# A change to a kernel

A Trainium2 kernel in Tile. Each change is traced through the code before it is run; then its result is given, and at the end why.

## The inputs

From the reference program:

~~~python
D_MODEL = 1024
BATCH = 1
SEQ = 256
DEPTH = 1
PLE_DIM = 256
EPS = 1e-6
SSD_HEADS = 16
SSD_HEAD_DIM = 64
SSD_INNER = SSD_HEADS * SSD_HEAD_DIM
SSD_GROUPS = 2
SSD_STATE = 64
SSD_CONV = 4
SSD_CHUNK = 128
SSD_CONV_CH = SSD_INNER + 2 * SSD_GROUPS * SSD_STATE
ATT_HEADS = 16
ATT_HEAD_DIM = 64
ATT_INNER = ATT_HEADS * ATT_HEAD_DIM
MOBA_BLOCK = 256
MOBA_TOPK = 3
MOBA_QCHUNK = 16
ROPE_THETA = 10000.0
IN_SPLITS = (SSD_INNER, SSD_CONV_CH, SSD_HEADS, ATT_INNER, ATT_INNER, ATT_INNER, D_MODEL, D_MODEL)
IN_WIDTH = 7440
N_GROUPS = 4
EXPERTS_PER_GROUP = 8
TOPK_IN_GROUP = 2
D_EXPERT = 256
kernel_name = "hybrid_ssd_moba_hiermoe_block"
~~~

The reference program's inputs, by name, type and shape:

~~~text
x: float32 [1, 256, 1024]
p: float32 [1, 1, 256, 256]
positions: int32 [1, 256]
attn_norm_w: float32 [1, 1024]
w_in: float32 [1, 1024, 7440]
conv_w: float32 [1, 4, 1280]
conv_b: float32 [1, 1280]
dt_bias: float32 [1, 16]
a_log: float32 [1, 16]
d_skip: float32 [1, 16]
ssd_norm_w: float32 [1, 1024]
w_ssd_out: float32 [1, 1024, 1024]
w_attn_out: float32 [1, 1024, 1024]
w_out: float32 [1, 1024, 1024]
moe_norm_w: float32 [1, 1024]
w_router_group: float32 [1, 1024, 4]
b_router_group: float32 [1, 4]
w_router_expert: float32 [1, 1024, 32]
b_router_expert: float32 [1, 32]
w_exp_gate: float32 [1, 4, 8, 1024, 256]
w_exp_up: float32 [1, 4, 8, 1024, 256]
w_exp_down: float32 [1, 4, 8, 256, 1024]
ple_norm_w: float32 [1, 1024]
w_ple: float32 [1, 256, 1024]
w_ple_gate: float32 [1, 1024, 1024]
final_norm_w: float32 [1024]
~~~

## The kernel

This version passes the check below. Parts that the changes do not touch are left out, as marked.

~~~python
from collections import deque
import numpy as np
import concourse.bass as bass
import concourse.tile as tile
from concourse import mybir
from concourse.bass import ds
F32 = mybir.dt.float32
F32R = mybir.dt.float32r
BF16 = mybir.dt.bfloat16
I32 = mybir.dt.int32
U32 = mybir.dt.uint32
AF = mybir.ActivationFunctionType
OP = mybir.AluOpType
AX = mybir.AxisListType
ET = mybir.EngineType
PSUM = bass.MemoryType.PSUM
DRAM = bass.MemoryType.DRAM
P = 128
D = 1024
S = 256
NT = S // P
NK = D // P
NE = 32
CAP = 32
PREFETCH = {171: 5, 100: 2, 170: 1, 130: 3, 108: 1, 155: 5}
SPLIT_AHEAD = 2
SPLIT_UNTIL = 56
LOAD_AHEAD = 4
LOAD_UNTIL = 26
NPRE = 22
FIRST = 1
SCORES_FIRST = 200
NT1 = ((6, 0), (7, 0))
OUT_ACT = 384
GU_ORDER = {(7, 1): ((0, 1, 2), (3,))}
EARLY_SPLITS = 5
SPLIT_FIRST = 260
PLE_AT = 72
EMBED_AT = 6
MAXOV = 16
EPS = 1e-6
NPAGE = 24
NQUART = 4
BIG = -1.0e30
MAGIC = 12582912.0
IN_CHUNKS = (
# ... lines 47 to 52 left out
def columns(widths):
    at, o = {}, 0
    for n, w in widths:
        at[n] = (o, w)
        o += w
    return at, o
CST, CSTW = columns((("slot1", 32), ("io32", 32), ("gid", 32), ("io16", 16), ("eid", 1), ("r32", 8)))
PAR, PARW = columns((("mnw", 8), ("pnw", 8), ("br", 36), ("even", 8)))
EARLY, EARLYW = columns((("triu", 128), ("zero", 128), ("cmask", 128), ("ones", 128), ("invf", 32),
                         ("cw", 40), ("cb", 10), ("snw", 8), ("dskip", 8), ("alog", 16), ("dtb", 16)))
CSAW = EARLY["cw"][0]
def two_over_pi_parts():
# ... lines 65 to 69 left out
    for _ in range(6):
# ... lines 71 to 74 left out
        e -= 11
    return parts
def split_row_blocks(w, cols):
    out = []
    for c0, cw in cols:
        for h in range(2):
            out.append(w[h * 512:(h + 1) * 512, c0:c0 + cw].reshape(4, P, cw).transpose(1, 0, 2).reshape(-1))
    return np.concatenate(out)
def rows_apart(w):
    e, r, c = w.shape
    return np.ascontiguousarray(w.reshape(e, r // P, P, c).transpose(0, 2, 1, 3)).reshape(e, r, c)
def feature_cols(v):
    return v.reshape(-1, P).T
def lay_out(a):
    half = [(0, 512), (512, 512)]
    c = np.zeros((P, CSTW), np.float32)
    ca = np.zeros((P, CSAW), np.float32)
    i = np.arange(P)
    def put(n, v):
        m, d = (CST, c) if n in CST else (EARLY, ca)
        d[:, m[n][0]:m[n][0] + m[n][1]] = v
    put("triu", i[:, None] <= i[None, :])
    put("ones", 1.0)
    put("cmask", np.where(i[None, :] <= i[:, None], 0.0, BIG))
    put("invf", 10000.0 ** (-np.arange(32) / 32))
    put("slot1", np.arange(1, 33))
    put("io32", np.arange(32))
    put("gid", np.arange(32) // 8)
    put("io16", np.arange(16))
    put("eid", i[:, None])
    put("r32", CAP * np.arange(1, 9))
    f = lambda n: np.asarray(a[n])[0]
    every = lambda v: np.broadcast_to(v, (P, len(v)))
    par = np.concatenate([
        feature_cols(f("moe_norm_w")),
        feature_cols(f("ple_norm_w")),
        every(np.concatenate([f("b_router_group"), f("b_router_expert")])),
        np.zeros((P, 8), np.float32),
    ], axis=1)
    par1 = np.concatenate([
        np.concatenate([feature_cols(f("conv_w")[t]) for t in range(4)], axis=1),
        feature_cols(f("conv_b")),
        feature_cols(f("ssd_norm_w")),
        feature_cols(np.repeat(f("d_skip"), 64)),
        every(f("a_log")),
        every(f("dt_bias")),
    ], axis=1)
    wr = np.concatenate([f("w_router_group"), f("w_router_expert")], axis=1)
    return {
        "ident": np.eye(P, dtype=np.float32),
        "cst": c,
        "rank_c": np.concatenate([i[:, None] < i[None, :], np.ones((P, P))], axis=1).astype(mybir.dt.np(BF16)),
        "csa": ca,
        "par": np.ascontiguousarray(par),
        "par1": np.ascontiguousarray(par1),
        "x": np.asarray(a["x"])[0],
        "p": np.asarray(a["p"])[0, 0],
        "pos": np.ascontiguousarray(np.asarray(a["positions"])[0].reshape(NT, P).T),
        "anw": f("attn_norm_w")[None],
        "fnw": np.asarray(a["final_norm_w"])[None],
        "wr": np.ascontiguousarray(wr.reshape(NK, P, 36).transpose(1, 0, 2)),
        "w_in": split_row_blocks(f("w_in"), [(c0, cw) for _, c0, cw in IN_CHUNKS]),
        "w_so": split_row_blocks(f("w_ssd_out"), half),
        "w_ao": split_row_blocks(f("w_attn_out"), half),
        "w_o": split_row_blocks(f("w_out"), half),
        "w_pg": split_row_blocks(f("w_ple_gate"), half),
        "w_ple": f("w_ple"),
        "w_g": rows_apart(f("w_exp_gate").reshape(NE, D, 256)),
        "w_u": rows_apart(f("w_exp_up").reshape(NE, D, 256)),
        "w_d": rows_apart(f("w_exp_down").reshape(NE, 256, D)),
    }
def build(tc, nc, A, out):
    from contextlib import ExitStack
    with ExitStack() as ctx:
        ctx.enter_context(tc.manual_schedule(engines={ET.SP}))
        emit(ctx, tc, nc, A, out)
def emit(ctx, tc, nc, A, out):
    V, SC, PE, G, SP = nc.vector, nc.scalar, nc.tensor, nc.gpsimd, nc.sync
    kp = ctx.enter_context(tc.tile_pool(name="keep", bufs=1))
    sm = ctx.enter_context(tc.tile_pool(name="small", bufs=2))
    pgp = ctx.enter_context(tc.tile_pool(name="pages", bufs=NPAGE))
    qp = ctx.enter_context(tc.tile_pool(name="quarter", bufs=NQUART))
    psp = ctx.enter_context(tc.tile_pool(name="psum", bufs=1, space=PSUM))
    drp = ctx.enter_context(tc.tile_pool(name="dram", bufs=1, space=DRAM))
    def pg(shape, name, dt=F32):
        return pgp.tile([P] + shape, dt, tag="pg", name=name)
    def qt(shape, name, dt=F32):
        return qp.tile([P] + shape, dt, tag="qt", name=name)
    def acc(name, n=2):
        return [psp.tile([P, 512], F32, tag="acc", name=f"{name}_{i}", bufs=4) for i in range(n)]
    def ps1(shape, name, parts=P, dt=F32):
        return psp.tile([parts] + shape, dt, tag="s", name=name, bufs=2)
    def ps2(shape, name, parts=P, dt=F32):
        return psp.tile([parts] + shape, dt, tag="pt", name=name, bufs=1)
    def ps3(shape, name, parts=P):
        return psp.tile([parts] + shape, F32, tag="o", name=name, bufs=1)
    mm = lambda o, l, r, start, stop: PE.matmul(o, l, r, start=start, stop=stop, skip_group_check=True)
    def mmh(o, l, r, start, stop):
        with tc.high_priority(offset=FIRST):
            mm(o, l, r, start, stop)
    def late(f):
        return lambda *a, **k: tc.keep_in_program_order(f(*a, **k))
    cst = kp.tile([P, CSTW], F32, name="cst")
    par = kp.tile([P, PARW], F32, name="par")
    C = lambda n: cst[:, CST[n][0]:CST[n][0] + CST[n][1]]
    R = lambda n: par[:, PAR[n][0]:PAR[n][0] + PAR[n][1]]
    x_sb = pg([NT, D], "x_sb")
    early = pg([2048], "early")
    E_ = lambda n: early[:, EARLY[n][0]:EARLY[n][0] + EARLY[n][1]]
    eo = [EARLYW]
    def et(shape, parts=P):
        n = int(np.prod(shape))
        a = early[0:parts, eo[0]:eo[0] + n]
        eo[0] += n
        assert eo[0] <= 2048
        if len(shape) == 1:
            return a
        names = "abcd"[:len(shape)]
        return a.rearrange(f"p ({' '.join(names)}) -> p {' '.join(names)}", **dict(zip(names, shape)))
    xn = pg([NT, D], "xn")
    spread = lambda n: bass.AP(tensor=A[n].tensor, offset=A[n].offset, ap=[[0, P], [1, D]])
    ident = kp.tile([P, P], F32, name="ident")
# ... lines 197 to 215 left out
    def w_load(b):
        n, h, src, off, cw = blocks[b]
        t = pg([4, cw], f"wr{b}")
        raws[b] = t
        tf = t.rearrange("p k c -> p (k c)")
        for o, n in ((0, 2 * cw), (2 * cw, 2 * cw)) if b == 0 else ((0, 4 * cw),):
            SP.dma_start(tf[:, o:o + n], bass.AP(tensor=A[src].tensor, offset=A[src].offset + off + o,
                                                 ap=[[4 * cw, P], [1, n]]))
            if b == 0 and o == 0:
                SP.dma_start(x_sb[:, 1, :], A["x"][P:2 * P, :])
    def split(hi, lo, raw, pieces, scales=None):
        n = raw.shape[1]
        if scales is not None:
            for i in range(n):
                sc = scales[:, i:i + 1]
                SC.activation(hi[:, i], raw[:, i], AF.Copy, scale=sc)
                V.scalar_tensor_tensor(lo[:, i], raw[:, i], sc, hi[:, i].bitcast(F32), op0=OP.mult, op1=OP.subtract)
            return
        st = n // pieces
        for i in range(pieces):
            split_rows(hi, lo, raw, slice(i * st, (i + 1) * st))
    def split_rows(hi, lo, raw, s):
        SC.copy(hi[:, s], raw[:, s])
        V.tensor_tensor(lo[:, s], raw[:, s], hi[:, s].bitcast(F32), op=OP.subtract)
    def w_split(b):
        cw = blocks[b][4]
        his[b], los[b] = pg([4, cw], f"wh{b}", F32R), pg([4, cw], f"wl{b}", F32R)
        with tc.high_priority(offset=SPLIT_FIRST if b > 2 else 1):
            split(his[b], los[b], raws.pop(b), 2)
    w_load(0)
    w_load(1)
    pos_i = kp.tile([P, NT], I32, name="pos_i")
    SP.dma_start(pos_i, A["pos"])
    rank_c = kp.tile([P, 2 * P], BF16, name="rank_c")
# ... lines 250 to 254 left out
    mhalf = kp.tile([P, 4], F32, name="mhalf")
    G.memset(mhalf, -0.5)
    def rms_inv(ss, n, scale, eps, name, E=V):
        v = sm.tile([P, n], F32, name="v" + name, tag="rv")
        r = sm.tile([P, n], F32, name="r" + name, tag="rr")
        E.tensor_scalar(v, ss, scale, eps, op0=OP.mult, op1=OP.add)
        G.tensor_tensor(r, v, mhalf[:, 0:n], op=OP.pow)
        return r
    hT_hi, hT_lo = pg([NK, S], "hT_hi", F32R), pg([NK, S], "hT_lo", F32R)
    inv1 = {}
    def norm_factor(t):
        if t == 0:
            ss = sm.tile([P, 2], F32, name="ss0")
# ... lines 268 to 270 left out
            tot = sm.tile([P, 1], F32, name="tot0")
            V.tensor_tensor(tot, ss[:, 0:1], ss[:, 1:2], op=OP.add)
        else:
# ... lines 274 to 276 left out
            tot = sm.tile([P, 1], F32, name="tot1")
            SC.activation(pg([D], "sq1"), x_sb[:, t, :], AF.Square, accum_out=tot)
        inv1[t] = rms_inv(tot, 1, 1.0 / D, EPS, f"a{t}")
    def norm_scale(t):
        for j in range(2):
            s = slice(512 * j, 512 * j + 512)
            if t:
                SC.activation(xn[:, t, s], xn[:, t, s], AF.Copy, scale=inv1[t])
            else:
                V.scalar_tensor_tensor(xn[:, t, s], x_sb[:, t, s], inv1[t], anb[:, s], op0=OP.mult, op1=OP.mult)
    def norm_transpose(t, j, between=lambda: None):
        ts_ = slice(t * P, (t + 1) * P)
        pt = ps1([4, P], f"hTp{t}{j}")
        for k4 in range(4):
            k = 4 * j + k4
            PE.transpose(pt[:, k4, :], xn[:, t, k * P:(k + 1) * P], ident)
        between()
        ks = slice(4 * j, 4 * j + 4)
        SC.copy(hT_hi[:, ks, ts_], pt)
        V.tensor_tensor(hT_lo[:, ks, ts_], pt, hT_hi[:, ks, ts_].bitcast(F32), op=OP.subtract)
    start = tc.manual_schedule(engines={ET.PE, ET.Activation, ET.DVE})
    start.__enter__()
    def row_splits(b):
        his[b], los[b] = (pg([4, blocks[b][4]], f"w{i}{b}", F32R) for i in "hl")
        rows = iter(range(4))
        def some_rows():
            i = next(rows)
            split_rows(his[b], los[b], raws[b], slice(i, i + 1))
            if i == 3:
                raws.pop(b)
        return some_rows
# ... lines 308 to 316 left out
    CW = lambda tap, f: cwh[:, tap * 10 + f:tap * 10 + f + 1]
    CB = lambda f: cwh[:, 40 + f:41 + f]
    trig = {}
    def emit_trig():
        W = NT * 32
# ... lines 322 to 327 left out
        posf = sm.tile([P, NT], F32, name="posf", tag="posf")
# ... lines 329 to 336 left out
        V.tensor_scalar(rd, pr, MAGIC, MAGIC, op0=OP.add, op1=OP.subtract)
        V.tensor_tensor(pr, pr, rd, op=OP.subtract)
# ... lines 339 to 341 left out
        V.tensor_scalar(r2, q, MAGIC, MAGIC, op0=OP.add, op1=OP.subtract)
        V.tensor_tensor(q, q, r2, op=OP.subtract)
# ... lines 344 to 346 left out
        for i, dst in enumerate((cs, sn)):
# ... lines 348 to 351 left out
    T = {}
# ... lines 353 to 394 left out
    def ensure(b, ahead=None):
        if ahead is None:
            ahead = SPLIT_AHEAD if b < SPLIT_UNTIL else 1
        while splitted[0] <= min(b + ahead, len(blocks) - 1):
            while loaded[0] <= min(splitted[0] + (LOAD_AHEAD if b < LOAD_UNTIL else 1), len(blocks) - 1):
                w_load(loaded[0])
                loaded[0] += 1
            w_split(splitted[0])
            splitted[0] += 1
    def conv_silu(ps, raw, u, f0, nf, name):
        for i in range(nf // 2):
            SC.copy(raw[:, 2 * i:2 * i + 2], ps[i])
        for f in range(nf):
            SC.activation(u[:, f, :], ps[f // 2][:, f % 2, :], AF.Identity, scale=CW(3, f0 + f), bias=CB(f0 + f))
        for f in range(nf):
            for d in (1, 2, 3):
                V.scalar_tensor_tensor(u[:, f, d:S], raw[:, f, 0:S - d], CW(3 - d, f0 + f), u[:, f, d:S],
                                       op0=OP.mult, op1=OP.add)
        SC.activation(raw, u, AF.Tanh)
        V.scalar_tensor_tensor(u, raw, 1.0, u, op0=OP.add, op1=OP.mult)
    def ev_bc():
        ssd_s = pg([4, 512], "ssd_s")
        T["ssd_s"] = ssd_s
        raw = ssd_s[:, 0].rearrange("p (f s) -> p f s", f=2)
        T["bc"] = ssd_s[:, 1].rearrange("p (f s) -> p f s", f=2)
        conv_silu(T.pop("ps_bc"), raw, T["bc"], 8, 2, "bc")
    def ev_x(c):
        if c == 0:
            T["xraw"] = pg([NK, S], "xraw")
            T["xs"] = pg([NK, S], "xsT")
        s = slice(4 * c, 4 * c + 4)
        conv_silu(T.pop(f"ps_x{c}"), T["xraw"][:, s], T["xs"][:, s], 4 * c, 4, f"x{c}")
        if c == 1:
            T.pop("xraw")
# ... lines 429 to 446 left out
    def ev_z(c):
        ps = T.pop(f"ps_z{c}")
        if c == 0:
            T["gz"] = pg([NK, S], "gz")
        for i in range(2):
            g = T["gz"][:, 4 * c + 2 * i:4 * c + 2 * i + 2]
            SC.activation(g, ps[i], AF.Tanh, scale=0.5)
            V.scalar_tensor_tensor(g, g, 1.0, ps[i], op0=OP.add, op1=OP.mult)
    def ev_g(n, c):
        ps = T.pop(f"ps_{n}{c}")
        if c == 0:
            T["t" + n] = pg([NK, S], "t" + n)
        for i in range(2):
            SC.activation(T["t" + n][:, 4 * c + 2 * i:4 * c + 2 * i + 2], ps[i], AF.Tanh, scale=0.5)
# ... lines 461 to 466 left out
        SC.activation(u, ab, AF.Exp, scale=-1.0)
        V.tensor_scalar(d, u, 2.0, None, op0=OP.add)
        V.reciprocal(d, d)
        V.tensor_tensor(s, u, d, op=OP.mult)
        V.tensor_tensor(z, s, s, op=OP.mult)
# ... lines 472 to 474 left out
        V.scalar_tensor_tensor(q, q, 2.0, s, op0=OP.add, op1=OP.mult)
# ... lines 476 to 482 left out
    def ssd():
# ... lines 484 to 501 left out
        scr = drp.tile([16, NT, P], F32, name="scr")
        SP.dma_start(scr, acT)
        LT = []
# ... lines 505 to 534 left out
        XC = pg([NT, D], "XC")
# ... lines 536 to 557 left out
        for _ in range(4):
# ... lines 559 to 579 left out
    def ssd_norm():
# ... lines 581 to 591 left out
        sc_ = sm.tile([P, 4], F32, name="ssqc", bufs=1)
        V.tensor_copy(sc_.rearrange("p (g t) -> p g t", g=2), pss[:, :, :, 0])
        inv = rms_inv(sc_, 4, 1.0 / 512, 4 * EPS, "ssd")
        for _ in range(3):
# ... lines 596 to 612 left out
        dst = pg([NK, S], f"rT{w}")
# ... lines 614 to 634 left out
    def attention():
# ... lines 636 to 638 left out
        def scores(f):
# ... lines 640 to 649 left out
            m, nm, su = (sm.tile([P, 4], F32, name=f"{n}{f}", tag=n, bufs=3) for n in ("m", "nm", "su"))
# ... lines 651 to 667 left out
        def trans(h):
            pt = ps2([3, P], f"eT{h}")
            for j in range(3):
                PE.transpose(pt[:, j, :], ex[h][:, j * P:(j + 1) * P], ident)
            (SC.copy if h % 2 else V.tensor_copy)(ex[h].rearrange("p (a b) -> p a b", a=3), pt)
        def pv(f):
            o = ps3([S], f"o{f}")
            for j in range(2):
                for hh in (1, 0):
                    h = 2 * f + hh
                    r = (0, S) if j == 0 else (S, 3 * P)
                    i = mm(o[64 * hh:64 * hh + 64, j * P:S], v[:, j, 64 * h:64 * h + 64], ex[h][:, r[0]:r[1]],
                           j == 0, j == 1)
                    if (j, hh) != (0, 1):
                        tc.keep_in_program_order(i)
            del ex[2 * f], ex[2 * f + 1]
            SC.copy(OT_hi[:, f, :], o)
            V.tensor_tensor(OT_lo[:, f, :], o, OT_hi[:, f, :].bitcast(F32), op=OP.subtract)
        for f in range(9):
# ... lines 687 to 697 left out
        T["OT_hi"], T["OT_lo"] = OT_hi, OT_lo
    EW = {}
    PG_ORDER = [(0, 0), (0, 1), (1, 0), (1, 1)]
    pgraw, tail = [], {}
    nload = [0]
    def expert_load(e, w):
        if w == "d":
            t = pg([2, D], f"wd{e}")
            SP.dma_start(t, A["w_d"][e].rearrange("(p c) d -> p c d", c=2))
        else:
            t = pg([NK, 256], f"w{w}{e}")
            SP.dma_start(t, A["w_" + w][e].rearrange("(p k) f -> p k f", k=NK))
        EW[w, e] = t
    def ple_load():
        tail["wple"] = pg([2, D], "wple")
        SP.dma_start(tail["wple"], A["w_ple"].rearrange("(k p) d -> p k d", p=P))
    def rows_load():
        page = pg([D + 2 * NT * 256], "rows")
        tail["pin"] = page[:, 0:NT * 256].rearrange("p (t f) -> p t f", t=NT)
        SP.dma_start(tail["pin"], A["p"].rearrange("(t p) f -> p t f", p=P))
        tail["fnw"] = page[:, NT * 256:NT * 256 + D]
        tail["pT"] = page[:, NT * 256 + D:].rearrange("p (k s) -> p k s", k=2)
        SP.dma_start(tail["fnw"], spread("fnw"))
    def ple_gate_load(kh, c):
        raw = pg([4, 512], f"pgr{kh}{c}")
        SP.dma_start(raw.rearrange("p k c -> p (k c)"),
                     bass.AP(tensor=A["w_pg"].tensor, offset=A["w_pg"].offset + (2 * c + kh) * P * 2048,
                             ap=[[2048, P], [1, 2048]]))
        pgraw.append(raw)
    queue = deque((expert_load, 4 * q + j, w) for q in range(NE // 4) for w in "gud" for j in range(4))
    queue.insert(PLE_AT, (ple_load,))
    queue.insert(PLE_AT, (rows_load,))
    queue.extend((ple_gate_load, kh, c) for kh, c in PG_ORDER)
    def prefetch(n):
        for _ in range(min(n, len(queue))):
            f, *a = queue.popleft()
            f(*a)
            nload[0] += 1
    sides = deque()
    def step(n=1):
        for _ in range(n):
            while sides:
                try:
                    next(sides[0])
                    break
                except StopIteration:
                    sides.popleft()
    step_no = [0]
    PRE = PREFETCH
    def tick():
        step()
        step_no[0] += 1
        prefetch(PRE.get(step_no[0], 0))
    def run(gen):
        for _ in gen:
            tick()
    b = 0
    T["dtv"] = kp.tile([P, NT, 16], F32, name="dtv")
# ... lines 756 to 817 left out
    V.tensor_tensor(wrw[:, :, 0:36], wrw[:, :, 0:36], R("mnw")[:, :, None].to_broadcast([P, NK, 36]), op=OP.mult)
# ... lines 819 to 842 left out
    lg = kp.tile([P, NT, 40], F32, name="lg")
    G.memset(lg[:, :, 4:8], BIG)
    mk = kp.tile([P, NT, NE], BF16, name="mk")
    comb = kp.tile([P, NT, NE], F32, name="comb")
    rk1 = kp.tile([P, NT, NE], F32, name="rk1")
    fac = kp.tile([P, NT, 2], F32, name="fac")
    nov_i = kp.tile([1, 1], I32, name="nov")
    def tn(shape, name, dt=F32, bufs=2):
        return sm.tile([P] + shape, dt, name=name, tag=name.rstrip("01"), bufs=bufs)
    half = lambda c: slice(512 * c, 512 * c + 512)
    ssm = [kp.tile([P, 2 + t], F32, name=f"ssm{t}") for t in range(NT)]
    xmT, plg, invm, top = {}, {}, {}, {}
    def x_mid(t, a, n):
        s = slice(a, a + n)
        V.scalar_tensor_tensor(x_sb[:, t, s], psos[t, a][:, 0:n], 0.5, x_sb[:, t, s],
                               op0=OP.mult, op1=OP.add)
    def x_square(t, a, n, i):
        SC.activation(qt([n], f"sqm{t}{i}"), x_sb[:, t, a:a + n], AF.Square, accum_out=ssm[t][:, i:i + 1])
    def x_trans(t, k0, n):
        pt = ps1([n, P], f"xmT{t}{k0}")
        for i in range(n):
            PE.transpose(pt[:, i, :], x_sb[:, t, (k0 + i) * P:(k0 + i + 1) * P], ident)
        xT = qt([n, P], f"xmTs{t}{k0}")
        SC.copy(xT, pt)
        for i in range(n):
            xmT[t, k0 + i] = xT[:, i]
    def x_logits(t, ks):
        if ks[0] == 0:
            plg[t] = (ps2 if t else ps3)([64], f"plg{t}")
        for k in ks:
            mm(plg[t], xmT.pop((t, k)), wrw[:, k, :], k == 0, k == NK - 1)
    def x_inv(t):
        sst = tn([1], f"sst{t}")
        V.tensor_reduce(sst, ssm[t], axis=AX.X, op=OP.add)
        invm[t] = rms_inv(sst, 1, 1.0 / D, EPS, f"m{t}")
    def x_fac(t):
        V.tensor_scalar(fac[:, t, 0:1], invm[t], 0.5, None, op0=OP.mult)
        V.scalar_tensor_tensor(fac[:, t, 1:2], invm[t], 0.5, invm[t], op0=OP.mult, op1=OP.mult)
# ... lines 881 to 904 left out
    def rank(t):
        prk = (ps2 if t else ps3)([NE], f"prk{t}")
        if t:
            mm(prk, onesb, mk[:, 0, :], True, False)
        mm(prk, trisb, mk[:, t, :], t == 0, True)
        V.scalar_tensor_tensor(rk1[:, t, :], prk, 1.0, mk[:, t, :], op0=OP.add, op1=OP.mult)
    def combine(t):
        g8, e8, oh1, oh2 = top[t]
        ng = tn([1], f"ng{t}")
        V.tensor_scalar(ng, g8[:, 0:1], -1.0, None, op0=OP.mult)
        d2 = tn([1], f"dd{t}")
        V.tensor_tensor(d2, e8[:, 1:2], e8[:, 0:1], op=OP.subtract)
        ge, gs = tn([4], f"ge{t}"), tn([1], f"gs{t}")
        SC.activation(ge, lg[:, t, 0:4], AF.Exp, bias=ng, accum_out=gs)
        SC.activation(d2, d2, AF.Exp)
        yield
        V.tensor_tensor(oh2, mk[:, t, :], oh1, op=OP.subtract)
        yield
        x_fac(t)
        yield
        V.scalar_tensor_tensor(gs, d2, 1.0, gs, op0=OP.add, op1=OP.mult)
        yield
        V.reciprocal(gs, gs)
        V.scalar_tensor_tensor(oh2, oh2, d2, oh1, op0=OP.mult, op1=OP.add)
        yield
        V.tensor_scalar(comb[:, t, :], oh2, gs, None, op0=OP.mult)
    def weave(*gens):
        gens = list(gens)
        while gens:
            for g in list(gens):
                try:
                    next(g)
                except StopIteration:
                    gens.remove(g)
    def count_rounds():
# ... lines 940 to 949 left out
        for _ in range(4):
            yield
        V.tensor_reduce(total, pm, axis=AX.X, op=OP.add)
        yield
        V.tensor_copy(nov_i, total)
        yield
    def select(sel, q, t):
        V.tensor_tensor(sel[:, t], rk1[:, t, 4 * q:4 * q + 4, None].to_broadcast([P, 4, CAP]),
                        C("slot1")[:, None, :].to_broadcast([P, 4, CAP]), op=OP.is_equal)
    def new_sel(q):
        return sm.tile([P, NT, 4, CAP], F32, name=f"sel{q}", tag="sel", bufs=2)
    def flat(sel, t):
        return sel[:, t].rearrange("p e c -> p (e c)")
    def gather_tiles(n, name):
        return [a[:, 0:4 * n].rearrange("p (k n) -> p k n", k=4) for a in acc("gat" + name)]
    def gather_mm(pgts, t, rhs):
        for k in range(NK):
            mm(pgts[k // 4][:, k % 4, :], x_sb[:, t, k * P:(k + 1) * P], rhs, t + k % 4 == 0, t == NT - 1)
    def gather_out(dst, pgts, ks, E):
        k, n = ks[0], len(ks)
        o = pgts[k // 4][:, k % 4:k % 4 + n]
        if E is V:
            V.tensor_tensor(dst[:, k:k + n, :], o, R("mnw")[:, k:k + n, None].to_broadcast(list(o.shape)), op=OP.mult)
        else:
            for i in range(n):
                SC.activation(dst[:, k + i, :], o[:, i], AF.Copy, scale=R("mnw")[:, k + i:k + i + 1])
    hTg = {}
    middle = tc.manual_schedule(engines={ET.PE, ET.Activation, ET.DVE, ET.Pool})
    middle.__enter__()
    ensure(b + 2), ensure(b + 3)
    out_proj(1, 0, 0, 512, range(4))
    x_mid(0, 0, 512)
# ... lines 982 to 990 left out
    out_proj(1, 1, 0, 512, (2, 3))
    his.pop(b + 2), los.pop(b + 2)
    x_logits(0, range(8))
    x_mid(1, 0, 512)
    x_square(1, 0, 512, 0)
    first = choose(0)
    for _ in range(5):
# ... lines 998 to 1005 left out
    out_proj(1, 1, 768, 256, (2, 3))
    his.pop(b + 3), los.pop(b + 3)
    mT = None
    x_mid(1, 768, 256)
# ... lines 1010 to 1014 left out
    x_logits(1, range(3, 8))
    sel = new_sel(0)
    select(sel, 0, 0)
    weave(choose(1))
    pgts = gather_tiles(P, "0")
    gather_mm(pgts, 0, flat(sel, 0))
    rank(1)
    select(sel, 0, 1)
    hT0 = pg([NK, 256], "hTg0")
    gather_mm(pgts, 1, flat(sel, 1))
    weave(combine(0))
    for k in (0, 4):
        gather_out(hT0[:, :, 0:P], pgts, (k, k + 1), V)
        gather_out(hT0[:, :, 0:P], pgts, (k + 2, k + 3), SC)
    hTg[0], hTg["page"] = (hT0[:, :, 0:P], sel), hT0
    weave(combine(1))
    prefetch(NPRE - nload[0])
    middle.__exit__(None, None, None)
    for _ in count_rounds():
        pass
    pgts = psos = wrw = None
    def gather(dst, rhs_of, n, name, E=V):
        pgts = gather_tiles(n, name)
        for t in range(NT):
            gather_mm(pgts, t, rhs_of(t))
        gather_out(dst, pgts, range(4), V)
        gather_out(dst, pgts, range(4, 8), E)
    def gather_quad(q):
        if q % 2 == 0:
            hTg["page"] = pg([NK, 256], f"hTg{q}")
        g, sel = hTg["page"][:, :, P * (q % 2):P * (q % 2) + P], new_sel(q)
        for t in range(NT):
            select(sel, q, t)
        gather(g, lambda t: flat(sel, t), P, str(q), SC)
        hTg[q] = g, sel
    def factors(sel, n, name):
        pf = ps3([2], "pf" + name, parts=n)
        for t in range(NT):
            mm(pf, sel(t), fac[:, t, :], t == 0, t == NT - 1)
        f = sm.tile([P, 2], F32, name="f" + name, tag="f", bufs=2)
        V.tensor_copy(f[0:n], pf)
        return f
    def hidden(pgu, f, n, name, filler=lambda: None):
        hq = qt([512], "hq" + name)
        hd = hq[:, 0:256]
        SC.activation(hd[0:n], pgu[:, 0:256], AF.Tanh, scale=f[0:n, 0:1])
        V.scalar_tensor_tensor(hd[0:n], hd[0:n], 1.0, pgu[:, 0:256], op0=OP.add, op1=OP.mult)
        V.scalar_tensor_tensor(hd[0:n], hd[0:n], f[0:n, 1:2], pgu[:, 256:512], op0=OP.mult, op1=OP.mult)
        filler()
        pt = ps2([2, n], "hdT" + name)
        for c in range(2):
            PE.transpose(pt[:, c, :], hd[0:n, c * P:(c + 1) * P], ident[0:n, 0:n])
        hT = hq[:, 256:512].rearrange("p (c n) -> p c n", c=2)
        SC.copy(hT[:, :, 0:n], pt)
        return hT
    def weights_T(sq, sw, n, name):
        pw = ps2([NT, P], "swT" + name, parts=n)
        for t in range(NT):
            PE.transpose(pw[:, t, :], sq[:, t * n:(t + 1) * n], ident)
        sw = sw.rearrange("p (t n) -> p t n", t=NT)
        SC.copy(sw[0:n], pw)
        return sw
    ys = []
    def scatter(sw, y, n, name):
        before = ys[0] if ys else x_sb
        if not ys:
            ys.append(pg([NT, D], "y_sb"))
        for t in range(NT):
            for c, po in enumerate(acc(f"sca{name}{t}")):
                s = slice(512 * c, 512 * c + 512)
                mm(po, sw[0:n, t, :], y[c][0:n], True, True)
                V.tensor_tensor(ys[0][:, t, s], before[:, t, s], po, op=OP.add)
    def combine_weights(q, sel):
        sq = qt([512], f"selw{q}")
        for t in range(NT):
            V.tensor_tensor(sq[:, t * P:(t + 1) * P].rearrange("p (e c) -> p e c", e=4), sel[:, t],
                            comb[:, t, 4 * q:4 * q + 4, None].to_broadcast([P, 4, CAP]), op=OP.mult)
        sw = weights_T(sq, sq[:, 256:512], P, str(q))
        return sw, factors(lambda t: flat(sel, t), P, str(q))
    def down(q, js, py, hT):
        for c in range(2):
            for n in range(2):
                for j in js:
                    mm(py[n][32 * j:32 * j + 32, :], hT[:, c, 32 * j:32 * j + 32],
                       EW["d", 4 * q + j][:, c, 512 * n:512 * n + 512], c == 0, c == 1)
        for j in js:
            EW.pop(("d", 4 * q + j))
    def quad(q, filler=lambda: None):
        if q:
            gather_quad(q)
        g, sel = hTg.pop(q)
        if q % 2:
            hTg.pop("page")
        es = range(4 * q, 4 * q + 4)
        pgu = ps1([512], f"gu{q}")
        for i, w in enumerate("gu"):
            if (q, i) == (7, 1):
                sw, f = combine_weights(q, sel)
            for js in GU_ORDER.get((q, i), ((0, 1, 2, 3),)):
                for k in range(NK):
                    for j in js:
                        mm(pgu[32 * j:32 * j + 32, 256 * i:256 * i + 256], g[:, k, 32 * j:32 * j + 32],
                           EW[w, 4 * q + j][:, k, :], k == 0, k == NK - 1)
                for j in js:
                    EW.pop((w, 4 * q + j))
                prefetch(len(js) - (q == 0 and i == 1))
        if q < 7:
            sw, f = combine_weights(q, sel)
        hT = hidden(pgu, f, P, str(q), filler)
        if q == 7:
            return sw, hT
        py = acc(f"py{q}")
        down(q, range(4), py, hT)
        prefetch(4)
        y = [qt([512], f"ye{q}{c}") for c in range(2)]
        for c in range(2):
            (V.tensor_copy if c else SC.copy)(y[c], py[c])
        scatter(sw, y, P, str(q))
    def overflow_rounds():
        nov = nc.values_load(nov_i, min_val=0, max_val=MAXOV - 1,
                             skip_runtime_bounds_check_because="512 choices fill at most 15 rounds beyond the first")
        with tc.For_i(0, nov, 1) as it:
            work = qt([512], "owork")
            pc = ps2([1], "ocnt", parts=NE)
            for t in range(NT):
# ... lines 1140 to 1154 left out
            V.tensor_tensor(oh, C("io16")[0:NE, None, :].to_broadcast([NE, 8, MAXOV]),
                            posr[:, :, None].to_broadcast([NE, 8, MAXOV]), op=OP.is_equal)
            V.tensor_tensor(oh, oh, ind[:, :, None].to_broadcast([NE, 8, MAXOV]), op=OP.mult)
            rhs, rhsb = work[0:NE, 16:16 + 2 * MAXOV], work[0:NE, 48:48 + MAXOV].bitcast(BF16)
            V.tensor_reduce(rhs[:, 0:MAXOV], oh.rearrange("p r i -> p i r"), axis=AX.X, op=OP.add)
            V.tensor_scalar(rhs[:, 0:MAXOV], rhs[:, 0:MAXOV], C("eid")[0:NE], None, op0=OP.mult)
            V.tensor_tensor(oh, oh, C("r32")[0:NE, :, None].to_broadcast([NE, 8, MAXOV]), op=OP.mult)
            V.tensor_reduce(rhs[:, MAXOV:2 * MAXOV], oh.rearrange("p r i -> p i r"), axis=AX.X, op=OP.add)
            V.tensor_copy(rhsb, rhs)
# ... lines 1164 to 1168 left out
            V.tensor_copy(lsi, pl[0:1, :])
            e = nc.values_load(lsi[0:1, ds(it, 1)], engines=[ET.SP, ET.DVE], min_val=0, max_val=NE - 1,
                               skip_runtime_bounds_check_because="an index of an expert")
            cur = sm.tile([P, NT, 2], F32, name="ocur", bufs=1)
            off = sm.tile([P, 1], F32, name="ooff", bufs=1)
            V.tensor_copy(off, lst[:, ds(it + MAXOV, 1)])
            V.tensor_copy(cur[:, :, 0:1], rk1[:, :, ds(e, 1)])
            V.tensor_copy(cur[:, :, 1:2], comb[:, :, ds(e, 1)])
            so = work[:, 128:128 + NT * CAP].rearrange("p (t c) -> p t c", t=NT)
            slots = work[:, 96:96 + CAP]
            V.tensor_scalar(slots, C("slot1"), off, None, op0=OP.add)
            for t in range(NT):
                V.tensor_scalar(so[:, t], slots, cur[:, t, 0:1], None, op0=OP.is_equal)
                V.tensor_scalar(work[:, 192 + t * CAP:192 + (t + 1) * CAP], so[:, t], cur[:, t, 1:2], None, op0=OP.mult)
            g = qt([NK, CAP], "ohTg")
            gather(g, lambda t: so[:, t], CAP, "o")
            pgu = ps1([512], "guo", parts=CAP)
            for i, w in enumerate(("w_g", "w_u")):
                for k2 in range(0, NK, 2):
                    ow = qt([2, 256], f"o{w}{k2}")
                    SP.dma_start(ow, A[w][ds(e, 1)].rearrange("a (p k) f -> p (a k) f", k=NK)[:, k2:k2 + 2, :])
                    for k in range(2):
                        mm(pgu[:, 256 * i:256 * i + 256], g[:, k2 + k, :], ow[:, k, :], k2 + k == 0, k2 + k == NK - 1)
            g = ow = None
            sw = weights_T(work[:, 192:192 + NT * CAP], work[:, 256:512], CAP, "o")
            f = factors(lambda t: so[:, t], CAP, "o")
            hT = hidden(pgu, f, CAP, "o")
            for n in range(2):
                s = slice(512 * n, 512 * n + 512)
                py = ps1([512], f"pyo{n}", parts=CAP)
                for c in range(2):
                    ow = qt([512], f"owd{n}{c}")
                    SP.dma_start(ow, A["w_d"][ds(e, 1)].rearrange("a (p c) d -> p (a c) d", c=2)[:, c, s])
                    mm(py, hT[:, c, 0:CAP], ow, c == 0, c == 1)
                ow = None
                y = qt([512], f"yo{n}")
                SC.copy(y[0:CAP], py)
                for t in range(NT):
                    po = acc(f"scao{n}{t}", 1)[0]
                    mm(po, sw[0:CAP, t, :], y[0:CAP], True, True)
                    V.tensor_tensor(ys[0][:, t, s], ys[0][:, t, s], po, op=OP.add)
    half = lambda c: slice(512 * c, 512 * c + 512)
    pe_ = {}
    def embed():
        pin, wple, pT = tail["pin"], tail.pop("wple"), tail["pT"]
        ppt = ps2([2, S], "ppT")
        for k in range(2):
            for t in range(NT):
                PE.transpose(ppt[:, k, t * P:(t + 1) * P], pin[:, t, k * P:(k + 1) * P], ident)
        SC.copy(pT, ppt)
        pe_[0] = pg([NT, D], "pemb")
        for t in range(NT):
            for c in range(2):
                pp = acc(f"pp{t}{c}", 1)[0]
                for k in range(2):
                    mm(pp, pT[:, k, t * P:(t + 1) * P], wple[:, k, half(c)], k == 0, k == 1)
                SC.activation(pe_[0][:, t, half(c)], pp, AF.Copy, scale=0.5)
    for q in range(7):
        if q == EMBED_AT:
            embed()
        quad(q)
    while len(queue) > 2:
        prefetch(1)
    y_sb = ys[0]
    pe_ = pe_[0]
    end = tc.manual_schedule(engines={ET.PE, ET.Activation, ET.DVE, ET.Pool})
    end.__enter__()
    po = {}
    def scatter7(t, c):
        po[t, c] = acc(f"sca7{t}{c}", 1)[0]
        mm(po[t, c], sw[:, t, :], y[c], True, True)
    def add7(t, c):
        V.tensor_tensor(y_sb[:, t, half(c)], y_sb[:, t, half(c)], po.pop((t, c)), op=OP.add)
    x3_hi, x3_lo = pg([NK, S], "x3_hi", F32R), pg([NK, S], "x3_lo", F32R)
    def x3_T(t, j):
        pt = ps1([4, P], f"x3T{t}{j}")
        for k4 in range(4):
            k = 4 * j + k4
            PE.transpose(pt[:, k4, :], y_sb[:, t, k * P:(k + 1) * P], ident)
        d = (slice(None), slice(4 * j, 4 * j + 4), slice(t * P, (t + 1) * P))
        return d, pt
    def x3_out(d, pt):
        SC.copy(x3_hi[d], pt)
        V.tensor_tensor(x3_lo[d], pt, x3_hi[d].bitcast(F32), op=OP.subtract)
    gw = {}
    def gate_hi(kh, c, rows):
        if (kh, c) not in gw:
            gw[kh, c] = [pg([4, 512], f"pg{i}{kh}{c}", F32R) for i in "hl"]
        raw = pgraw[PG_ORDER.index((kh, c))]
        for i in rows:
            SC.activation(gw[kh, c][0][:, i], raw[:, i], AF.Copy, scale=R("pnw")[:, 4 * kh + i:4 * kh + i + 1])
    def gate_lo(kh, c, rows):
        hi, lo = gw[kh, c]
        raw = pgraw[PG_ORDER.index((kh, c))]
        for i in rows:
            sc = R("pnw")[:, 4 * kh + i:4 * kh + i + 1]
            V.scalar_tensor_tensor(lo[:, i], raw[:, i], sc, hi[:, i].bitcast(F32), op0=OP.mult, op1=OP.subtract)
    def gate_rows(kh, c, rows):
        gate_hi(kh, c, rows)
        gate_lo(kh, c, rows)
    pgate = {}
    def ple_gate(t, a, n, kh, passes=((0, 1, 2),)):
        if (t, a) not in pgate:
            pgate[t, a] = acc(f"pgate{t}{a}", 1)[0] if a < 768 else ps3([512], "pgateq")
        o = pgate[t, a][:, 0:n]
        ts_, s = slice(t * P, (t + 1) * P), slice(a % 512, a % 512 + n)
        hi, lo = gw[kh, a // 512]
        for ps in passes:
            for k4 in range(4):
                k = 4 * kh + k4
                for p in ps:
                    mm(o, (x3_lo if p == 1 else x3_hi)[:, k, ts_], (lo if p == 2 else hi)[:, k4, s],
                       k == p == 0, k == NK - 1 and p == 2)
    inv3 = {}
    def inverse3(t):
        ss = tn([1], f"ss3{t}")
        SC.activation(junk[:, t], y_sb[:, t, :], AF.Square, accum_out=ss)
        inv = rms_inv(ss, 1, 1.0 / D, EPS, f"p{t}")
        inv3[t] = tn([1], f"hinv{t}")
        V.tensor_scalar(inv3[t], inv, 0.5, None, op0=OP.mult)
    fnw = tail["fnw"]
    fin, ssf, fac3 = {}, {}, {}
    def gated(t, a, n):
        if t not in fin:
            fin[t], ssf[t] = pg([2, D], f"fin{t}"), []
        SC.activation(fin[t][:, 0, a:a + n], pgate[t, a][:, 0:n], AF.Tanh, scale=inv3[t])
    def add_gated(t, a, n, between=lambda: None):
        s = slice(a, a + n)
        th = fin[t][:, 0, s]
        V.scalar_tensor_tensor(th, th, 1.0, pe_[:, t, s], op0=OP.add, op1=OP.mult)
        between()
        V.tensor_tensor(y_sb[:, t, s], y_sb[:, t, s], th, op=OP.add)
    def squares(t, a, n):
        s = slice(a, a + n)
        ssf[t].append(tn([1], f"ssf{t}{a}", F32, 1))
        SC.activation(fin[t][:, 0, s], y_sb[:, t, s], AF.Square, accum_out=ssf[t][-1])
    def mean_square(t, i):
        u = tn([1], f"vf{t}{i}")
        V.tensor_scalar(u, ssf[t][i], 1.0 / D, fac3[t] if i else EPS, op0=OP.mult, op1=OP.add)
        fac3[t] = u
    def out_factor(t):
        r = tn([1], f"rf{t}")
        G.tensor_tensor(r, fac3[t], mhalf[:, 0:1], op=OP.pow)
        return r
    def times_fnw(t, a, n, E):
        s = slice(a, a + n)
        E.tensor_tensor(fin[t][:, 1, s], y_sb[:, t, s], fnw[:, s], op=OP.mult)
    def put_out(t, inv):
        for s in (slice(0, OUT_ACT), slice(OUT_ACT, D)):
            o = fin[t][:, 0, s]
            if s.start:
                V.tensor_scalar(o, fin[t][:, 1, s], inv, None, op0=OP.mult)
            else:
                SC.activation(o, fin[t][:, 1, s], AF.Copy, scale=inv)
            SP.dma_start(out[t * P:(t + 1) * P, s], o)
    sw, hT = quad(7)
    py = acc("py7")
    down(7, (0, 1, 2), py, hT)
    down(7, (3,), py, hT)
    hT = None
    y = [qt([512], f"ye7{c}") for c in range(2)]
    SC.copy(y[0], py[0])
    V.tensor_copy(y[1], py[1])
    for c in range(2):
        for t in range(NT):
            scatter7(t, c)
            add7(t, c)
    gate_hi(0, 0, range(4))
    end.__exit__(None, None, None)
    sw = y = None
    overflow_rounds()
    prefetch(2)
    end = tc.manual_schedule(engines={ET.PE, ET.Activation, ET.DVE, ET.Pool})
    end.__enter__()
    d00 = x3_T(0, 0)
    d10 = x3_T(1, 0)
    x3_out(*d00)
    gate_lo(0, 0, (0, 1))
# ... lines 1347 to 1394 left out
def kernel(**inputs):
    import concourse.bacc as bacc
    from concourse.bass_utils import run_bass_kernel_spmd
    nc = bacc.Bacc("TRN2", target_bir_lowering=False, num_devices=1)
    arrays = lay_out(inputs)
    aps = {n: nc.dram_tensor("in_" + n, v.shape, mybir.dt.from_np(v.dtype), kind="ExternalInput").ap()
           for n, v in arrays.items()}
    out = nc.dram_tensor("out", (S, D), F32, kind="ExternalOutput").ap()
    with tile.TileContext(nc, schedule_with_timeline_sim=True) as tc:
        build(tc, nc, aps, out)
    r = run_bass_kernel_spmd(nc, [{"in_" + n: np.ascontiguousarray(v) for n, v in arrays.items()}], core_ids=[0])
    return r.results[0]["out"].reshape(1, S, D)
~~~

## The check

Each version is built for the chip and then run in the instruction-level simulator with its race detector on. The run must end, and the outputs must be finite and agree with the reference within bounds. A version can fail by a data race, a semaphore race, a deadlock, NaN or inf, wrong values, a read of memory that it has not written, or a refusal by the build. The simulator fills memory that was never written with NaN and refuses most reads of bytes that still belong to an earlier tile. Tile gives a tile its slot at its first write; tiles of one tag take their slots in the order in which the code first writes them, while other ready work may be reordered; a deadlock over slots is found when the kernel is built. The race detector takes semaphore waits and drains, with what follows from them, as order. Queue order serves between TensorE's matmuls and transposes, except in the row-tile case below; on another engine it does not order a compute instruction's write after an earlier compute instruction's read, whatever the distance. It also counts as data races, when nothing orders them, two engines on one PSUM bank and 32-partition quadrant, reads included; two matmuls from different row tiles of one tiling mode into one bank and quadrant; and two Pool instructions in which different Q7 cores both read or both write the same 16 partitions, the cores being counted from each operand's start partition. A wait on an engine's compute instruction covers its earlier compute instructions. Most reads of SBUF or PSUM bytes last written under another tensor's name are refused, padding included.

## Change 1, to the kernel above

~~~diff
--- before.py
+++ after.py
@@ -22,12 +22,12 @@
 NK = D // P
 NE = 32
 CAP = 32
-PREFETCH = {171: 5, 100: 2, 170: 1, 130: 3, 108: 1, 155: 5}
+PREFETCH = {100: 2, 108: 1, 130: 4, 140: 2, 150: 2, 158: 1, 168: 1, 170: 1, 171: 5}
 SPLIT_AHEAD = 2
-SPLIT_UNTIL = 56
+SPLIT_UNTIL = 32
 LOAD_AHEAD = 4
 LOAD_UNTIL = 26
-NPRE = 22
+NPRE = 23
 FIRST = 1
 SCORES_FIRST = 200
 NT1 = ((6, 0), (7, 0))
@@ -85,6 +85,9 @@
     return np.ascontiguousarray(w.reshape(e, r // P, P, c).transpose(0, 2, 1, 3)).reshape(e, r, c)
 def feature_cols(v):
     return v.reshape(-1, P).T
+def halves_apart(w):
+    e, r, c = w.shape
+    return np.ascontiguousarray(w.reshape(e, 2, P, 2, c // 2).transpose(0, 2, 3, 1, 4)).reshape(e, 2 * r, c // 2)
 def lay_out(a):
     half = [(0, 512), (512, 512)]
     c = np.zeros((P, CSTW), np.float32)
@@ -141,7 +144,7 @@
         "w_ple": f("w_ple"),
         "w_g": rows_apart(f("w_exp_gate").reshape(NE, D, 256)),
         "w_u": rows_apart(f("w_exp_up").reshape(NE, D, 256)),
-        "w_d": rows_apart(f("w_exp_down").reshape(NE, 256, D)),
+        "w_d": halves_apart(f("w_exp_down").reshape(NE, 256, D)),
     }
 def build(tc, nc, A, out):
     from contextlib import ExitStack
@@ -701,13 +704,15 @@
     pgraw, tail = [], {}
     nload = [0]
     def expert_load(e, w):
-        if w == "d":
-            t = pg([2, D], f"wd{e}")
-            SP.dma_start(t, A["w_d"][e].rearrange("(p c) d -> p c d", c=2))
+        if w[0] == "d":
+            if w != "d1":
+                EW["d", e] = pg([4, 512], f"wd{e}")
+            r = slice(2 * int(w[1]), 2 * int(w[1]) + 2) if w[1:] else slice(0, 4)
+            SP.dma_start(EW["d", e][:, r], A["w_d"][e].rearrange("(p r) d -> p r d", r=4)[:, r])
         else:
             t = pg([NK, 256], f"w{w}{e}")
             SP.dma_start(t, A["w_" + w][e].rearrange("(p k) f -> p k f", k=NK))
-        EW[w, e] = t
+            EW[w, e] = t
     def ple_load():
         tail["wple"] = pg([2, D], "wple")
         SP.dma_start(tail["wple"], A["w_ple"].rearrange("(k p) d -> p k d", p=P))
@@ -725,9 +730,12 @@
                              ap=[[2048, P], [1, 2048]]))
         pgraw.append(raw)
     queue = deque((expert_load, 4 * q + j, w) for q in range(NE // 4) for w in "gud" for j in range(4))
+    for _ in range(4):
+        queue.pop()
+    queue.extend((expert_load, NE - 4 + j, w) for w in ("d0", "d1") for j in range(4))
     queue.insert(PLE_AT, (ple_load,))
     queue.insert(PLE_AT, (rows_load,))
-    queue.extend((ple_gate_load, kh, c) for kh, c in PG_ORDER)
+    queue.extend((ple_gate_load, kh, c) for kh, c in PG_ORDER[:2])
     def prefetch(n):
         for _ in range(min(n, len(queue))):
             f, *a = queue.popleft()
@@ -969,10 +977,10 @@
         k, n = ks[0], len(ks)
         o = pgts[k // 4][:, k % 4:k % 4 + n]
         if E is V:
-            V.tensor_tensor(dst[:, k:k + n, :], o, R("mnw")[:, k:k + n, None].to_broadcast(list(o.shape)), op=OP.mult)
+            V.tensor_tensor(dst(k, k + n), o, R("mnw")[:, k:k + n, None].to_broadcast(list(o.shape)), op=OP.mult)
         else:
             for i in range(n):
-                SC.activation(dst[:, k + i, :], o[:, i], AF.Copy, scale=R("mnw")[:, k + i:k + i + 1])
+                SC.activation(dst(k + i, k + i + 1)[:, 0], o[:, i], AF.Copy, scale=R("mnw")[:, k + i:k + i + 1])
     hTg = {}
     middle = tc.manual_schedule(engines={ET.PE, ET.Activation, ET.DVE, ET.Pool})
     middle.__enter__()
@@ -1020,13 +1028,13 @@
     gather_mm(pgts, 0, flat(sel, 0))
     rank(1)
     select(sel, 0, 1)
-    hT0 = pg([NK, 256], "hTg0")
+    hT0 = [qt([4, P], f"hTg0{i}") for i in range(2)]
     gather_mm(pgts, 1, flat(sel, 1))
     weave(combine(0))
     for k in (0, 4):
-        gather_out(hT0[:, :, 0:P], pgts, (k, k + 1), V)
-        gather_out(hT0[:, :, 0:P], pgts, (k + 2, k + 3), SC)
-    hTg[0], hTg["page"] = (hT0[:, :, 0:P], sel), hT0
+        gather_out(lambda a, b: hT0[a // 4][:, a % 4:a % 4 + b - a], pgts, (k, k + 1), V)
+        gather_out(lambda a, b: hT0[a // 4][:, a % 4:a % 4 + b - a], pgts, (k + 2, k + 3), SC)
+    hTg[0] = (lambda k: hT0[k // 4][:, k % 4]), sel
     weave(combine(1))
     prefetch(NPRE - nload[0])
     middle.__exit__(None, None, None)
@@ -1040,13 +1048,13 @@
         gather_out(dst, pgts, range(4), V)
         gather_out(dst, pgts, range(4, 8), E)
     def gather_quad(q):
-        if q % 2 == 0:
+        if q == 1 or q % 2 == 0:
             hTg["page"] = pg([NK, 256], f"hTg{q}")
         g, sel = hTg["page"][:, :, P * (q % 2):P * (q % 2) + P], new_sel(q)
         for t in range(NT):
             select(sel, q, t)
-        gather(g, lambda t: flat(sel, t), P, str(q), SC)
-        hTg[q] = g, sel
+        gather(lambda a, b: g[:, a:b], lambda t: flat(sel, t), P, str(q), SC)
+        hTg[q] = (lambda k: g[:, k]), sel
     def factors(sel, n, name):
         pf = ps3([2], "pf" + name, parts=n)
         for t in range(NT):
@@ -1091,14 +1099,14 @@
                             comb[:, t, 4 * q:4 * q + 4, None].to_broadcast([P, 4, CAP]), op=OP.mult)
         sw = weights_T(sq, sq[:, 256:512], P, str(q))
         return sw, factors(lambda t: flat(sel, t), P, str(q))
-    def down(q, js, py, hT):
+    def down(q, n, py, hT):
         for c in range(2):
-            for n in range(2):
-                for j in js:
-                    mm(py[n][32 * j:32 * j + 32, :], hT[:, c, 32 * j:32 * j + 32],
-                       EW["d", 4 * q + j][:, c, 512 * n:512 * n + 512], c == 0, c == 1)
-        for j in js:
-            EW.pop(("d", 4 * q + j))
+            for j in range(4):
+                mm(py[n][32 * j:32 * j + 32, :], hT[:, c, 32 * j:32 * j + 32],
+                   EW["d", 4 * q + j][:, 2 * n + c, :], c == 0, c == 1)
+        if n:
+            for j in range(4):
+                EW.pop(("d", 4 * q + j))
     def quad(q, filler=lambda: None):
         if q:
             gather_quad(q)
@@ -1113,18 +1121,21 @@
             for js in GU_ORDER.get((q, i), ((0, 1, 2, 3),)):
                 for k in range(NK):
                     for j in js:
-                        mm(pgu[32 * j:32 * j + 32, 256 * i:256 * i + 256], g[:, k, 32 * j:32 * j + 32],
+                        mm(pgu[32 * j:32 * j + 32, 256 * i:256 * i + 256], g(k)[:, 32 * j:32 * j + 32],
                            EW[w, 4 * q + j][:, k, :], k == 0, k == NK - 1)
                 for j in js:
                     EW.pop((w, 4 * q + j))
-                prefetch(len(js) - (q == 0 and i == 1))
+                prefetch(len(js) - (q == 0))
+        if q == 0:
+            g = None
+            hT0.clear()
         if q < 7:
             sw, f = combine_weights(q, sel)
         hT = hidden(pgu, f, P, str(q), filler)
         if q == 7:
             return sw, hT
         py = acc(f"py{q}")
-        down(q, range(4), py, hT)
+        down(q, 0, py, hT), down(q, 1, py, hT)
         prefetch(4)
         y = [qt([512], f"ye{q}{c}") for c in range(2)]
         for c in range(2):
@@ -1181,7 +1192,7 @@
                 V.tensor_scalar(so[:, t], slots, cur[:, t, 0:1], None, op0=OP.is_equal)
                 V.tensor_scalar(work[:, 192 + t * CAP:192 + (t + 1) * CAP], so[:, t], cur[:, t, 1:2], None, op0=OP.mult)
             g = qt([NK, CAP], "ohTg")
-            gather(g, lambda t: so[:, t], CAP, "o")
+            gather(lambda a, b: g[:, a:b], lambda t: so[:, t], CAP, "o")
             pgu = ps1([512], "guo", parts=CAP)
             for i, w in enumerate(("w_g", "w_u")):
                 for k2 in range(0, NK, 2):
@@ -1198,7 +1209,7 @@
                 py = ps1([512], f"pyo{n}", parts=CAP)
                 for c in range(2):
                     ow = qt([512], f"owd{n}{c}")
-                    SP.dma_start(ow, A["w_d"][ds(e, 1)].rearrange("a (p c) d -> p (a c) d", c=2)[:, c, s])
+                    SP.dma_start(ow, A["w_d"][ds(e, 1)].rearrange("a (p r) d -> p (a r) d", r=4)[:, 2 * n + c, :])
                     mm(py, hT[:, c, 0:CAP], ow, c == 0, c == 1)
                 ow = None
                 y = qt([512], f"yo{n}")
@@ -1227,7 +1238,7 @@
         if q == EMBED_AT:
             embed()
         quad(q)
-    while len(queue) > 2:
+    while queue:
         prefetch(1)
     y_sb = ys[0]
     pe_ = pe_[0]
@@ -1323,21 +1334,19 @@
             SP.dma_start(out[t * P:(t + 1) * P, s], o)
     sw, hT = quad(7)
     py = acc("py7")
-    down(7, (0, 1, 2), py, hT)
-    down(7, (3,), py, hT)
-    hT = None
     y = [qt([512], f"ye7{c}") for c in range(2)]
-    SC.copy(y[0], py[0])
-    V.tensor_copy(y[1], py[1])
     for c in range(2):
+        down(7, c, py, hT)
+        (V.tensor_copy if c else SC.copy)(y[c], py[c])
         for t in range(NT):
             scatter7(t, c)
             add7(t, c)
+    hT = None
     gate_hi(0, 0, range(4))
     end.__exit__(None, None, None)
     sw = y = None
     overflow_rounds()
-    prefetch(2)
+    ple_gate_load(*PG_ORDER[2]), ple_gate_load(*PG_ORDER[3])
     end = tc.manual_schedule(engines={ET.PE, ET.Activation, ET.DVE, ET.Pool})
     end.__enter__()
     d00 = x3_T(0, 0)
~~~

### Trace

1. Hunks in order.
   - Constants: `PREFETCH` is retimed, `SPLIT_UNTIL` goes 56 to 32, `NPRE` 22 to 23 (tag "pg", 24 slots).
   - `halves_apart` and `"w_d"`: new DRAM layout (32, 512, 512).
   - `expert_load`: a "d" page becomes [4, 512], with half loads "d0" and "d1".
   - Queue: the last four "d" entries become eight halves; two gate loads leave it.
   - `gather_out`: `dst` becomes a function.
   - `hT0`: one page becomes two "qt" tiles, cleared in `quad(0)`.
   - `gather_quad`: a page is also taken at q = 1.
   - `down`: one half n per call, index `2 * n + c`.
   - `quad`: `g(k)`; prefetch 3 and 3 at q = 0.
   - Overflow: `w_d` indexing and the `gather` call.
   - Tail: `while queue`; `quad(7)`'s down, copies and scatters are interleaved; gate loads 2 and 3 follow the overflow loop.

2. Does the new layout agree with its readers? Source row is c*128 + p and source column n*512 + d. `reshape(e, 2, P, 2, c // 2)` has axes (e, c, p, n, d), and `transpose(0, 2, 3, 1, 4)` gives (e, p, n, c, d). The new row is therefore 4p + 2n + c. The load's `"(p r) d -> p r d"` with r = 4 gives r = 2n + c.
   `down` multiplies `hT[:, c, ...]`, whose partition p holds hidden feature c*128 + p, by `[:, 2 * n + c, :]`. First trip n=0, c=0 reads r 0; last n=1, c=1 reads r 3. Overflow takes `"a (p r) d -> p (a r) d"` at `2 * n + c`, a [128, 512] operand for `ow`. All three agree.

3. Can a half page be read unwritten? "d0" has `w != "d1"`, so it creates the tile and loads rows 0:2. "d1" finds `EW["d", e]` and loads rows 2:4. Plain "d" has an empty `w[1:]` and loads 0:4. The queue order is four d0, then four d1, so the tile always exists first.
   `down(7, 0)` reads rows 0 and 1, `down(7, 1)` rows 2 and 3; the pop stands under `if n:`. Two DMAs into one page are disjoint, and the slot's release is awaited by SP before d0 is issued; d1 follows on SP in program order, which `manual_schedule(engines={ET.SP})` fixes. Tile supplies the completion wait for each reader; the Trainium skill's DMA page demands exactly that completion semaphore. No gap remains.

4. Are enough loads issued? The queue is 96 - 4 + 8 + 2 + 2 = 104. Retimed prefetches total 2+1+4+2+2+1+1+1+5 = 19, and the middle raises that to 23. Quad 0 adds 3 + 3 + 4, giving 33, as the old 22 + 4 + 3 + 4 did. Then 45, 57, 69, 81, 93 after quads 1 to 5. Item 93 is the last "u"; d0 is items 94 to 97, d1 98 to 101, gates 102 and 103. Quad 6 asks for 12 and receives the remaining 11. Every weight is queued before its use.

5. Do pages exceed 24 from quad 0 on?
   - Start: `x_sb` + 23 experts = 24. The old count was `x_sb` + `hT0` + 22, also 24.
   - Gate: 24 - 4 + 3 = 23; up: 22; down: 22 - 4 + 4 = 22; `y_sb` makes 23; quad 1's page 24.
   - Quads 1 to 5 replace twelve by twelve. The page goes at odd q and returns at even q.
   - Before quad 6: x, y, rows, wple and 19 experts are 23; `pemb` makes 24. wple is freed when `embed` returns, and the new page makes 24.
   - Quad 6: 24 after gate (u31 and three d0), 21 after up (one d0, three d1 without a page), 19 after down with two gates.
   No point exceeds 24, and the tail holds no more than the earlier version, which already had all four gate pages by then.

6. Does the earlier prefetching fill the pool before the middle? Cumulative loads, old then new: 6/7 at step 130, 6/9 at 140, 6/11 at 150, 11/11 at 155, 12/14 at 170, 17/19 at 171. Against that, `SPLIT_UNTIL = 32` splits one block less ahead for b from 32, holding about two pages fewer. The live pages in those steps depend on the partly left-out attention, `out_proj` and `ssd`, so no total can be formed; this stays open as a deadlock risk.

7. Do the quarter slots suffice? `hT0` takes two of four, each 512 floats, the existing size. Earlier `xT` tiles are dropped when `x_logits(1, range(3, 8))` pops them. In quad 0 `g = None` and `hT0.clear()` come before `combine_weights` creates `sq`. The lambdas share the list, so clearing it drops both tiles. Then `sq`, `hq` and two `ye` make 4. `count_rounds` is partly left out.
   At quad 7, `sw`, `hT`, `y[0]` and `y[1]` are 4 as well; `hT = None` and `sw = y = None` precede the overflow loop.

8. Are the `dst` shapes legal? V at k = 0 gets `hT0[0][:, 0:2]`, at k = 4 `hT0[1][:, 0:2]`; both [128, 2, 128], matching `o`. SC at k+i = 7 gets `hT0[1][:, 3:4][:, 0]`, [128, 128]. Later quads use `g[:, a:b]`, with (0, 4) on V and single rows on SC. All eight k are written, and `g(k)` reads `hT0[k // 4][:, k % 4]`. At q = 1 only the upper half of the page is written, and only that half is read.

9. Can quad 7's interleaving lock or collide? First writes under "acc" run py0, sca00, sca10, py1, sca01, sca11. At worst py0, py1 and the scatter tiles in flight, each released by its `add7`, share four slots.
   PE: down 0, scatters, down 1, scatters. ACT: copy `y[0]`. DVE: two adds, copy `y[1]`, two adds. Each wait points to something earlier in this order, so there is no cycle. py0 and py1 are separate tiles, hence separate banks. Within one, j selects a quadrant, c = 0 starts and c = 1 accumulates; per the Trainium skill's PSUM page, start clears bits only in the written quadrants of that bank, so the four groups stay independent.

10. Are the moved gate loads in time? `gate_hi(0, 0, ...)` reads `pgraw[0]`, loaded in quad 6. Entries 2 and 3 are appended after the loop, in the `PG_ORDER` position that `index` returns. Their readers can only be in the later section, partly left out, and `gate_lo(0, 0, ...)` there uses entry 0.

11. No fault appears in the printed lines. The riskiest new access is `down(7, 1)` reading rows 2:4 of a page filled by two DMAs; the queue's d0-then-d1 extension, drained in quad 6, closes it. The remaining doubt is page pressure at steps 130 to 171, which would show as a deadlock at build. The forecast is a pass.

Verdict before the run: it passes the check (chance of passing: 80 in 100).

### Result

The version passed the check. It also gave the right result on a Trainium2 chip.

## Why change 1 passed

A near version deadlocked:

~~~text
DeadlockException: Deadlock detected!
Tile hTg1_3376 (needed by I-3398, InstTensorTensor from kernel.py::980) is waiting for a slot of tag 'pg' of pool 'pages' (bufs=24); all of that tag's slots are held by wd4_3215, wd5_3217, wd6_3219, wd7_3267, wd8_3355, wd9_3357, wg10_3273, wg11_3307, wg4_2936, wg5_2950, wg6_2975, wg7_2977, wg8_3269, wg9_3271, wu10_3351, wu11_3353, wu4_2979, wu5_2981, wu6_2983, wu7_3213, wu8_3309, wu9_3311, x_sb_76, y_sb_3363.
Tile sel4_3886 (needed by I-3887, InstTensorTensor from kernel.py::965) is waiting for a slot of tag 'sel' of pool 'small' (bufs=2); all of that tag's slots are held by sel2_3547, sel3_3716.
[cut]
~~~

From that version to this one:

~~~diff
--- before.py
+++ after.py
@@ -1126,5 +1126,5 @@
                 for j in js:
                     EW.pop((w, 4 * q + j))
-                prefetch(len(js) - (q == 0 and i == 1))
+                prefetch(len(js) - (q == 0))
         if q == 0:
             g = None
~~~

The place that the near version overfills is tag "pg", 24 slots, where quad 1 asks for its gather page. `NPRE` is 23, so quad 0 starts with `x_sb` and 23 expert pages. With `prefetch(len(js) - (q == 0))` the gate pass frees four and loads three, the up pass does the same, and the down pass frees four and loads four. That leaves 22 pages, `y_sb` makes 23, and hTg1 takes the 24th.

The near version subtracted one only when `i == 1`, so the gate pass loaded four. Loads after quad 0 were then 23 + 4 + 3 + 4 = 34 instead of 33. The message lists exactly that: six wd, eight wg and eight wu pages, with `x_sb_76` and `y_sb_3363`, make 24, and `hTg1_3376` finds no slot. The listed weights belong to experts 4 to 11, and they are freed only after their own quads' matmuls, which need quad 1's gather first. The second complaint, `sel4_3886` behind sel2 and sel3, is likely a consequence.

The old kernel could use the `i == 1` form because it began with 22 loads and already held `hT0` as a page, which quad 1 reused. The deciding rule, that a first write waits while all slots of its tag are held, comes from the message; the counts come from the code.

The trace in hindsight. Step 5 decided it: 24, 23, 22, 22, 23, then hTg1 as the 24th recounts correctly, and one load more gives the near version's deadlock. Step 4's 33 loads after quad 0 are one fewer than the 34 behind that message. Step 6 left page pressure between steps 130 and 171 open because `attention`, `out_proj` and `ssd` are partly left out; the successful build settles it for this schedule. Step 7 leaned on the partly unseen `count_rounds`, and step 10 on the partly left-out last section; the passing run agrees with both.

To carry over. When a scratch tile leaves a page pool and a prefetch takes its slot, recount the live pages at every later first write of that tag, especially where a page once reused must now be newly taken.
